# A change to a kernel

A Trainium2 kernel in raw Bass. Each change is traced through the code before it is run; then its result is given, and at the end why.

## The inputs

From the reference program:

~~~python
D_MODEL = 1024
BATCH = 1
SEQ = 1024
DEPTH = 2
D_MIX = D_MODEL
HEAD_DIM = 64
NSA_WIDTH = D_MIX // 2
CONV_WIDTH = D_MIX - NSA_WIDTH
N_HEADS = NSA_WIDTH // HEAD_DIM
N_KV = 2
GROUP = N_HEADS // N_KV
N_CONV_GROUPS = CONV_WIDTH // HEAD_DIM
KV_W = N_KV * HEAD_DIM
N_BRANCH = 3
ROT_DIM = HEAD_DIM // 4
ROPE_THETA = 500000.0
CMP_LEN = 32
CMP_STRIDE = 16
CMP_HIDDEN = 128
SEL_BLOCK = 64
N_SEL = 8
WINDOW = 512
Q_BLOCK = 64
CONV_K = 3
D_FF = 2816
EPS = 1e-6
N_IN = NSA_WIDTH + 6 * KV_W + N_HEADS * N_BRANCH + 3 * CONV_WIDTH
kernel_name = "hymba_nsa_shortconv_convffn_adaln"
_drawn_inputs = setup_inputs
def setup_inputs(seed: int = 0) -> dict:
    key = jax.random.key(seed)
    ks = jax.random.split(key, 24)
    f32 = jnp.float32
    def nrm(k, shape, scale):
        return jax.random.normal(k, shape, f32) * scale
    x = nrm(ks[0], (BATCH, SEQ, D_MODEL), 1.0)
    c = nrm(ks[1], (BATCH, D_MODEL), 1.0)
    offs = jax.random.randint(ks[2], (BATCH, 1), 0, 4096, dtype=jnp.int32)
    positions = (offs + jnp.arange(SEQ, dtype=jnp.int32)[None, :]).astype(jnp.int32)
    return {
        "x": x,
        "c": c,
        "positions": positions,
        "w_mod": nrm(ks[3], (DEPTH, D_MODEL, 6 * D_MODEL), 0.5 * D_MODEL ** -0.5),
        "b_mod": nrm(ks[4], (DEPTH, 6 * D_MODEL), 0.02),
        "norm1_g": 1.0 + nrm(ks[5], (DEPTH, D_MODEL), 0.02),
        "w_in": nrm(ks[6], (DEPTH, D_MODEL, N_IN), D_MODEL ** -0.5),
        "cmp_pe_k": nrm(ks[7], (DEPTH, CMP_LEN, HEAD_DIM), 0.1),
        "cmp_w1_k": nrm(ks[8], (DEPTH, CMP_LEN * HEAD_DIM, CMP_HIDDEN), (CMP_LEN * HEAD_DIM) ** -0.5),
        "cmp_w2_k": nrm(ks[9], (DEPTH, CMP_HIDDEN, HEAD_DIM), CMP_HIDDEN ** -0.5),
        "cmp_pe_v": nrm(ks[10], (DEPTH, CMP_LEN, HEAD_DIM), 0.1),
        "cmp_w1_v": nrm(ks[11], (DEPTH, CMP_LEN * HEAD_DIM, CMP_HIDDEN), (CMP_LEN * HEAD_DIM) ** -0.5),
        "cmp_w2_v": nrm(ks[12], (DEPTH, CMP_HIDDEN, HEAD_DIM), CMP_HIDDEN ** -0.5),
        "conv_w": nrm(ks[13], (DEPTH, CONV_K, CONV_WIDTH), CONV_K ** -0.5),
        "grp_g_attn": 1.0 + nrm(ks[14], (DEPTH, NSA_WIDTH), 0.02),
        "grp_g_conv": 1.0 + nrm(ks[15], (DEPTH, CONV_WIDTH), 0.02),
        "w_out": nrm(ks[16], (DEPTH, D_MIX, D_MODEL), D_MIX ** -0.5),
        "norm2_g": 1.0 + nrm(ks[17], (DEPTH, D_MODEL), 0.02),
        "ffn_up": nrm(ks[18], (DEPTH, D_MODEL, 2 * D_FF), D_MODEL ** -0.5),
        "ffn_conv": nrm(ks[19], (DEPTH, CONV_K, 2 * D_FF), CONV_K ** -0.5),
        "ffn_down": nrm(ks[20], (DEPTH, D_FF, D_MODEL), D_FF ** -0.5),
        "final_g": 1.0 + nrm(ks[21], (D_MODEL,), 0.02),
    }
def setup_inputs(seed=0):
    import zlib
    import numpy as np
    out = dict(_drawn_inputs(seed))
    spreads = {}
    factors = {'norm1_g': 4.631,
     'cmp_pe_k': 8.0,
     'grp_g_attn': 8.0,
     'grp_g_conv': 8.0,
     'norm2_g': 6.64,
     'final_g': 7.461,
     'cmp_pe_v': 2.969}
    for name, (base, spread) in spreads.items():
        noise = np.random.default_rng([zlib.crc32(name.encode()), seed]).standard_normal(out[name].shape)
        drawn = base * np.exp(spread * noise) if base else spread * noise
        out[name] = __import__('jax').numpy.asarray(drawn.astype(out[name].dtype))
    for name, factor in factors.items():
        out[name] = (out[name] * factor).astype(out[name].dtype)
    return out
~~~

## The kernel

This version passes the check below. Parts that the changes do not touch are left out, as marked.

~~~python
from contextlib import ExitStack
import concourse.bass as bass
from concourse import mybir
F32 = mybir.dt.float32
F32R = mybir.dt.float32r
BF16 = mybir.dt.bfloat16
I32 = mybir.dt.int32
ALU = mybir.AluOpType
ACT = mybir.ActivationFunctionType
AX = mybir.AxisListType.X
P = 128
D = 1024
KD = D // P
S = 1024
HS = 512
NT = S // P
DEPTH = 2
HD = 64
NH = 8
NKV = 2
NC = NH // NKV
DFF = 2816
NF = DFF // P
ROUNDS = ((0, 4), (4, 4), (8, 4), (12, 4), (16, 3), (19, 3))
NCMP = 63
NBLK = 16
# ... lines 27 to 37 left out
PB_MOD, P_N1, P_N2, P_GA, P_GC, P_CW, P_T2 = 0, 48, 56, 64, 68, 72, 84
P_T0, P_T1 = 128, 172
P_PEK, P_PEV = 216, 248
NPRM = 280
W_LAYER = 52
W_Q, W_K, W_C1, W_CV, W_WO, W_FF = 0, 2, 4, 8, 14, 18
W_ROUND = tuple(sum(nf + 2 for _, nf in ROUNDS[:r]) for r in range(len(ROUNDS)))
W_FFN = W_LAYER - W_FF
ADDED = KD * len(ROUNDS)
M_LAYER = 24
M_FIRST = 8
# ... lines 49 to 56 stand in the diff
    def inc(self, ins):
        ins.then_inc(self.sem, 1)
# ... lines 59 to 61 left out
    def enter(self, iv, per):
        self.stack.append((self.base, self.k, per))
        self.base, self.k = self.base + self.k + iv * per, 0
    def leave(self, n):
        base, k, per = self.stack.pop()
        assert self.k == per, f"{self.sem}: {self.k} increments in a body said to have {per}"
        self.base, self.k = base, k + n * per
# ... lines 69 to 83 left out
def build(nc, x, c, positions, w_mod, b_mod, norm1_g, w_in, cmp_pe_k, cmp_w1_k, cmp_w2_k, cmp_pe_v,
          cmp_w1_v, cmp_w2_v, conv_w, grp_g_attn, grp_g_conv, w_out, norm2_g, ffn_up, ffn_conv,
          ffn_down, final_g, k_f32, k_mask, out):
    with ExitStack() as ctx:
# ... lines 88 to 91 left out
        ps = ctx.enter_context(nc.psum_tensor("ps", [P, 8, HS], F32))
# ... lines 93 to 105 left out
        qT = big[:, 0:4, :]
# ... lines 107 to 110 left out
        mixc = big[:, 12:16, :]
# ... lines 112 to 120 left out
        gate = sb("gate", [P, NT, 3 * NH])
        wm = sb("wm", [P, 2, KD // 2, 2 * P])
        accm = sb("accm", [P, 2 * P])
        raw = sb("raw", [P, 2, S])
        sq = sb("sq", [P, 2, S])
        acc = sb("acc", [P, S])
        rt = sb("rt", [P, S])
        kf = sb("kf", [P, k_f32.shape[1]])
        kb = sb("kb", [P, k_mask.shape[1]], BF16)
        qs = sb("qs", [P, NC, P])
        prow = sb("prow", [P, 3, P])
        prm = sb("prm", [P, NPRM])
# ... lines 133 to 136 left out
        cact = sb("cact", [P, 3, KD])
# ... lines 138 to 142 left out
        sc = raw[:, 1, 0:512].rearrange("p (c g n) -> p c g n", g=2, n=HD)
        pc = raw[:, 1, 512:1024].rearrange("p (c g n) -> p c g n", g=2, n=HD)
# ... lines 145 to 147 left out
        imp = sb("imp", [P, 2, 2, NBLK])
        cmpa = raw[:, 0, 0:512].rearrange("p (g j i) -> p g j i", g=2, j=NBLK)
        cmpb = raw[:, 0, 512:1024].rearrange("p (g j i) -> p g j i", g=2, j=NBLK)
        rank = sb("rank", [P, 2, NBLK])
        selb = sb("selb", [P, 2, HD], BF16)
# ... lines 153 to 160 left out
        cmask = kf[:, 385:897].rearrange("p (t n) -> p t n", t=NT)
        keep = kf[:, 897:1153].rearrange("p (t a j) -> p t a j", t=NT, a=2)
        ltm = kf[:, 1153:1409].rearrange("p (j i) -> p j i", j=NBLK)
        identb = kb[:, 0:128]
# ... lines 165 to 168 left out
        pos_in = sem("pos_in")
# ... lines 170 to 175 left out
        cact_ready = sem("cact_ready")
# ... lines 177 to 182 left out
        w_used = [sem(f"w_used{i}") for i in range(2)]
        wm_in = [sem(f"wm_in{i}") for i in range(2)]
        wm_used = [sem(f"wm_used{i}") for i in range(2)]
        wv_in = sem("wv_in")
        w2_in = sem("w2_in")
        mod_done = sem("mod_done")
# ... lines 189 to 193 left out
        ss_done = sem("ss_done")
# ... lines 195 to 197 left out
        h_ready = sem("h_ready")
        pj_copied = sem("pj_copied")
        rot_done = sem("rot_done")
        rope_done = sem("rope_done")
# ... lines 202 to 213 left out
        qsc_ready = sem("qsc_ready")
        cs_done = sem("cs_done")
        cs_shifted = sem("cs_shifted")
        cs_exp = sem("cs_exp")
        pc_ready = sem("pc_ready")
# ... lines 219 to 221 left out
        oc_read = sem("oc_read")
        sel_ready = sem("sel_ready")
        selT_done = sem("selT_done")
        selT_ready = sem("selT_ready")
        mixc_ready = sem("mixc_ready")
# ... lines 227 to 242 left out
        u_ready = sem("u_ready")
        silu_ready = sem("silu_ready")
        w_high = [sem(f"w_high{i}") for i in range(2)]
        w_split = [sem(f"w_split{i}") for i in range(2)]
        h_high = sem("h_high")
# ... lines 248 to 261 left out
        def apart(eng):
            eng.sem_inc(waited, 1)
        @block.sync
        def _(sp):
            def load_mod(l, m, n):
                for b in range(2):
                    sp.wait_ge(wm_used[b], n + 1)
                    sp.dma_start(wm[:, b, :, :], w_mod[l, b * HS:b * HS + HS, bass.ds(m * P, 2 * P)].rearrange(
                        "(k p) f -> p k f", p=P)).then_inc(wm_in[b], 16)
            def load_w(slot, n, w, l, col, row0=0, nk=KD):
                sp.wait_ge(w_used[slot], n + 1)
                src = w[l, row0:row0 + nk * P, bass.ds(col, P)].rearrange("(k p) f -> p k f", p=P)
                sp.dma_start(wr[:, slot, 0:4, :], src[:, 0:4, :]).then_inc(w_in_sem[slot], 16)
                sp.dma_start(wr[:, slot, 4:nk, :], src[:, 4:nk, :]).then_inc(w_in_sem[slot], 16)
            sp.dma_start(crow[0:8, :], c.rearrange("o (k f) -> (o k) f", f=P)).then_inc(const_in, 16)
            sp.dma_start(crow[8:16, :], final_g.rearrange("(k f) -> k f", f=P)).then_inc(const_in, 16)
# ... lines 278 to 289 stand in the diff
                rows = [(0, PB_MOD, b_mod[l, :].rearrange("(r f) -> r f", f=P), 48),
# ... lines 291 to 307 left out
                ml, wl = l * M_LAYER + M_FIRST, l * W_LAYER
# ... lines 309 to 361 left out
            with sp.Fori(0, 4) as t:
                for s in range(2):
                    sp.wait_ge(fin_copied[s], t + 1)
                    sp.dma_start(out[0, bass.ds((t * 2 + s) * P, P), :], raw[:, s, :]).then_inc(out_done[s], 16)
            for s in range(2):
                sp.wait_ge(out_done[s], 16 * 4)
        @block.tensor
# ... lines 369 to 374 stand in the diff
            pe.sem_inc(pv_done, 1)
            pe.sem_inc(cs_done, 1)
            def mod_pair(n, col0):
                pe.wait_ge(wm_used[1], n + 2)
                for s in range(2):
# ... lines 380 to 391 stand in the diff
                    if after is not None:
                        after(hf)
            def sum_squares(n):
                pe.wait_ge(sq_added, n + 2)
                for hf in range(2):
                    mm = pe.matmul(ps[:, 4 + hf, :], ones, acc[:, hf * HS:hf * HS + HS], start=True, stop=True)
# ... lines 398 to 403 stand in the diff
                    pe.wait_ge(x_kept[s], t + 1)
                    for k in range(KD):
# ... lines 406 to 413 stand in the diff
                nk = len(tiles) * P
# ... lines 415 to 418 left out
                for b in range((nk + HS - 1) // HS):
# ... lines 420 to 429 left out
                    for m, (at, n, lhs, rhs) in enumerate(masks):
                        pe.matmul(bank[:, at:at + n], lhs, rhs, start=(m == 0), stop=False,
                                  skip_group_check=True)
# ... lines 433 to 461 left out
            with pe.Fori(0, DEPTH) as l:
# ... lines 463 to 520 left out
                pe.wait_ge(v_copied, l * NT + NT)
# ... lines 522 to 531 stand in the diff
                                for g in range(2):
                                    mm = pe.matmul(ps[:, 4 + g, cc * HD:cc * HD + HD],
# ... lines 534 to 547 stand in the diff
                                mm = pe.matmul(ps[64 * g:64 * g + 64, 4, :], vcN[64 * g:64 * g + 64, :],
# ... lines 549 to 575 stand in the diff
                        if not ends(i, last, j, 3):
                            scores(l, *ahead(i, c, last, j, 3))
# ... lines 578 to 590 left out
                with pe.Fori(0, 4) as t:
                    for s in range(2):
                        pe.wait_ge(wo_added, l * 8 + t * 2 + (s + 1))
                        pe.wait_ge(wo_in[s], l * 64 + t * 16 + 16)
                        gemm(s, wl + W_WO + t, lambda k: mixa[:, k, :] if k < 4 else mixc[:, k - 4, :],
                             ks=(4, 5, 6, 7, 0, 1, 2, 3),
                             before=lambda k: pe.wait_ge(mixa_ready, l * 4 + k + 1) if k < 4 else None)
                sum_squares(l * SQ_LAYER + SQ_FIRST + 12)
                def three(out, w, k, cols, hi, lo, first, last):
                    for m, (a, b) in enumerate(((w_hi, hi), (w_hi, lo), (w_lo, hi))):
# ... lines 601 to 606 stand in the diff
                        pe.wait_ge(w_split[s], l * W_FFN + t + (W_ROUND[r] + 1))
                        pe.wait_ge(u_ready, l * (2 * NF) + t * 2 + (2 * f0 + s + 1))
                        if s == 1 and r > 0:
                            pe.wait_ge(dn_added, l * ADDED + (KD * r + 2))
# ... lines 611 to 618 stand in the diff
                                mm.then_inc(w_used[s], 1)
                            elif s == 0 and pair is not None:
                                mod_pair(ml + 16 + pair, pair * 2)
                def down(r, t, s):
# ... lines 623 to 626 left out
                    for k, b in groups:
# ... lines 628 to 632 left out
                        if first and k == nf - 1 and b == 0:
                            pe.wait_ge(y_ready, l * NF + (f0 + nf + 1))
# ... lines 635 to 637 left out
                        if k == nf - 1:
# ... lines 639 to 647 stand in the diff
                        with pe.Fori(0, nf) as t:
                            up(r, t, t + 3 if r == 1 else None)
                    pe.wait_ge(y_ready, l * NF + (f0 + nf))
# ... lines 651 to 665 left out
        def _(act):
# ... lines 667 to 670 left out
            def slot(s):
# ... lines 672 to 678 left out
            def root(n):
                act.wait_ge(ms_ready, n + 1)
                act.activation(rt[:, :], rt[:, :], ACT.Sqrt).then_inc(rms_ready, 1)
# ... lines 682 to 699 left out
            def softmax(l, i, c, j):
                g, window = j % 2, j // 2
                nk = len(key_tiles(i, window)) * P
                n = l * JOBS + c * 4 + (16 * i + j)
                act.wait_ge(smax_ready, n + 1)
                if not (isinstance(c, int) and c == 0 and i == 0):
                    act.wait_ge(t_done, l * GROUPS + groups_before(i, c, j, 3) + 1)
                apart(act)
                act.activation(probs[:, j, 0:nk], slot(g)[:, 0:nk], ACT.Exp, bias=smax[:, g, 1:2], scale=SCALE,
                               accum_out=ssum[:, j:j + 1]).then_inc(p_ready, 1)
# ... lines 710 to 716 left out
            with act.Fori(0, DEPTH) as l:
# ... lines 718 to 744 left out
                with act.Fori(0, 2) as t:
                    for p in range(12):
                        n, m = p // 2, p // 2 // 3
                        mm = l * 4 + t * 2 + m
                        if p % 2:
# ... lines 750 to 753 left out
                            elif n % 3 == 1:
                                act.wait_ge(cv_prod, mm + 2)
                                apart(act)
                                act.activation(mixc[:, bass.ds(t * 2 + m, 1), :].rearrange("p a f -> p (a f)"),
                                               cprod, ACT.Identity,
                                               scale=prm[:, bass.ds(t * 2 + (P_CW + 8 + m), 1)]).then_inc(cv_tap, 1)
                            else:
                                square(mixc[:, bass.ds(t * 2 + m, 1), :].rearrange("p a f -> p (a f)"),
                                       m, sl + t * 2 + m, (cv_out, mm + 2))
                        u = l * NT + t * 4 + p // 3
# ... lines 764 to 782 stand in the diff
                        if not ends(i, last, j, 3):
# ... lines 784 to 808 left out
                for r, (f0, nf) in enumerate(ROUNDS):
                    last = r == len(ROUNDS) - 1
                    w0 = W_ROUND[r]
                    def up(t, width):
                        for s in range(2):
                            if s == 0:
                                act.wait_ge(prod_ready, l * NF + t + (f0 + 1))
                            act.wait_ge(w_used[s], wl + t + (W_FF + w0 + 2))
                            apart(act)
                            act.activation(raw[:, s, :], slot(s), ACT.Identity,
                                           scale=prm[:, bass.ds(t + (P_T2 + f0 + NF * s), 1)]).then_inc(u_tap, 1)
                            high_weights(s, t + (w0 + 1), width)
                        act.wait_ge(u_ready, l * (2 * NF) + t * 2 + (2 * f0 + 1 + 2))
                        act.wait_ge(y_ready, l * NF + t + (f0 + 1))
                        apart(act)
                        act.activation(sq[:, 0, :], raw[:, 0, :], ACT.Silu).then_inc(silu_ready, 1)
                        act.wait_ge(prod_ready, l * NF + t + (f0 + 2))
                        apart(act)
                        act.activation(y_hi[:, bass.ds(t, 1), :].rearrange("p a f -> p (a f)"), sq[:, 0, :],
                                       ACT.Copy).then_inc(y_high, 1)
# ... lines 829 to 840 left out
            for t in range(0, NT, 2):
# ... lines 842 to 844 left out
                act.activation(raw[:, 0, :], slot(0), ACT.Copy).then_inc(fin_copied[0], 1)
# ... lines 846 to 857 stand in the diff
                    w = wm[:, b, :, :]
                    steps = [(w, w, cact[:, 2, 4 * b:4 * b + 4].unsqueeze(2).to_broadcast([P, 4, 2 * P]), ALU.mult),
                             (w[:, 0:2, :], w[:, 0:2, :], w[:, 2:4, :], ALU.add)]
                    if b == 0:
                        steps += [(accm[:, :], w[:, 0, :], w[:, 1, :], ALU.add)]
                    else:
                        steps += [(w[:, 0, :], w[:, 0, :], w[:, 1, :], ALU.add),
                                  (accm[:, :], accm[:, :], w[:, 0, :], ALU.add)]
                    for dst, in0, in1, op in steps[:-1]:
                        summed.inc(pool.tensor_tensor(dst, in0, in1, op))
                        summed.wait()
                    if b == 1:
                        pool.wait_ge(wm_used[0], n + 2)
                    dst, in0, in1, op = steps[-1]
                    ins = pool.tensor_tensor(dst, in0, in1, op)
                    ins.then_inc(wm_used[b], 1)
# ... lines 874 to 878 left out
            def add(s, n, zeros):
                pool.wait_ge(sq_ready, n + 1)
                pool.wait_ge(sq_added, n + 2)
# ... lines 882 to 897 stand in the diff
                    mod_products(ml + t)
# ... lines 899 to 915 stand in the diff
                pool.wait_ge(ss_done, l * 4 + 2)
                apart(pool)
                def stage_queries(i, cc):
                    pool.wait_ge(s_done, l * JOBS + i * 16 + cc * 4 + 1)
                    pool.tensor_copy(qs[:, 0, :], qT[:, bass.ds(cc, 1), bass.ds(i * P, P)].rearrange(
                        "p a f -> p (a f)")).then_inc(qs_ready, 1)
                def add_attention(i):
                    pool.wait_ge(att_sq, l * NT + i + 1)
                    apart(pool)
                    pool.tensor_tensor(sq[:, 0, 0:256], sq[:, 0, 0:256], sq[:, 0, 256:512],
                                       ALU.add).then_inc(att_part, 1)
                    pool.wait_ge(att_part, l * NT + i + 1)
                    apart(pool)
                    pool.tensor_tensor(acc[:, bass.ds(i * P, P)], sq[:, 0, 0:128], sq[:, 0, 128:256],
                                       ALU.add).then_inc(att_added, 1)
                with pool.Fori(0, NC) as cc:
                    stage_queries(0, cc)
                with pool.Fori(0, NT - 1) as i:
                    with pool.Fori(0, NC) as cc:
                        stage_queries(i + 1, cc)
                    add_attention(i)
# ... lines 937 to 952 left out
                for r, (f0, nf) in enumerate(ROUNDS):
                    last = r == len(ROUNDS) - 1
                    def up(t, width):
                        for s in range(2):
                            if r < 2:
                                mod_products(ml + 16 + 4 * r + t, (s,))
                            low_weights(s, t + (W_ROUND[r] + 1), width)
                        low(y_lo[:, bass.ds(t, 1), :].rearrange("p a f -> p (a f)"), sq[:, 0, :],
                            y_hi[:, bass.ds(t, 1), :].rearrange("p a f -> p (a f)"),
                            y_high, l * NF + t + (f0 + 1), y_ready)
# ... lines 963 to 976 left out
        def _(dve):
# ... lines 978 to 991 left out
            def own(ins):
                v.inc(ins)
                v.wait()
            def slot(s):
# ... lines 996 to 1007 stand in the diff
            own(dve.memset(selb[:, :, :], 0.0))
# ... lines 1009 to 1031 left out
            def row_max(l, i, c, j):
                g = j % 2
                nk = len(key_tiles(i, j // 2)) * P
                dve.wait_ge(s_done, l * JOBS + c * 4 + (16 * i + j + 2))
                own(dve.tensor_reduce(smax[:, g, 0:1], slot(g)[:, 0:nk], AX, ALU.max))
                dve.tensor_scalar(smax[:, g, 1:2], smax[:, g, 0:1], -SCALE, None, ALU.mult).then_inc(smax_ready, 1)
            def normalise(l, i, c, j):
                g, window = j % 2, j // 2
                nk = len(key_tiles(i, window)) * P
                dve.wait_ge(p_ready, l * JOBS + c * 4 + (16 * i + j + 3))
                own(dve.tensor_scalar(rsum[:, 0, j:j + 1], ssum[:, j:j + 1], 1e-30, None, ALU.max))
                own(dve.reciprocal(rsum[:, 1, j:j + 1], rsum[:, 0, j:j + 1]))
                dve.tensor_scalar(probs[:, j, 0:nk], probs[:, j, 0:nk], rsum[:, 1, j:j + 1],
                                  gate[:, i, bass.ds(c * 3 + (12 * g + 1 + window), 1)],
                                  ALU.mult, ALU.mult).then_inc(pn_ready, 1)
            def finish_tile(l, i):
                dve.wait_ge(pv_done, l * JOBS + (16 * i + 16 + 1))
                dst = mixa[:, :, i * P:i * P + P]
                dve.tensor_tensor(dst, dst, ps[:, 6 + i % 2, :].rearrange("p (c q) -> p c q", q=P),
                                  ALU.add).then_inc(o_read, 1)
            with dve.Fori(0, DEPTH) as l:
                v.enter(l, VEC_LAYER)
# ... lines 1054 to 1060 stand in the diff
                                             in1=prm[:, P_N1:P_N1 + 8], op0=ALU.add, op1=ALU.mult))
                inverse_rms(l * 4, D)
                for k in range(KD):
                    dve.scalar_tensor_tensor(out=hT[:, k, :], in0=xT[:, k, :], scalar=gsc[:, 0, k:k + 1],
                                             in1=rt[:, :], op0=ALU.mult, op1=ALU.mult).then_inc(xn_ready, 1)
# ... lines 1066 to 1079 left out
                def add_positions(src, a, prm0):
                    for b in range(2):
                        ins = dve.tensor_tensor(
# ... lines 1083 to 1108 left out
                with dve.Fori(0, 2) as t:
                    v.enter(t, VEC_CONV)
                    def conv(n):
# ... lines 1112 to 1124 left out
                        elif n % 3 == 2:
                            dve.wait_ge(w_used[n % 2], wl + t * 3 + (W_CV + n // 2 + 2))
                            dve.tensor_tensor(dst, slot(n % 2), dst, ALU.mult).then_inc(cv_out, 1)
                    def bcast(a, n):
                        return a.unsqueeze(2).to_broadcast([P, NH, n])
                    def compressed_softmax(u):
# ... lines 1131 to 1140 stand in the diff
                                          ALU.subtract).then_inc(cs_shifted, 1)
                        dve.wait_ge(cs_exp, n + 1)
                        own(dve.tensor_reduce(cm[:, 0, :], flat(pc[:, :, :, :]), AX, ALU.add))
                        own(dve.tensor_scalar(cm[:, 1, :], cm[:, 0, :], 1e-30, None, ALU.max))
# ... lines 1145 to 1157 stand in the diff
                        own(dve.tensor_reduce(imp[:, 0, :, :].rearrange("p g j -> p (g j)"),
                                              pg[:, :, :].rearrange("p g (j a) -> p (g j) a", a=4), AX, ALU.add))
                        own(dve.tensor_tensor(imp[:, 0, :, 1:NBLK], imp[:, 0, :, 1:NBLK],
                                              pg[:, :, 3:60:4], ALU.add))
# ... lines 1162 to 1173 stand in the diff
                        dve.tensor_scalar(selb[:, :, 0:NBLK], rank[:, :, :], NSEL - 0.5, BIG,
                                          ALU.is_ge, ALU.mult).then_inc(sel_ready, 1)
                    def compressed_output(u):
                        n = l * NT + u
# ... lines 1178 to 1183 stand in the diff
                        if p % 2:
# ... lines 1185 to 1210 stand in the diff
                            row_max(l, *ahead(i, c, last, j, 3))
                        if not ends(i, last, j, 2):
                            normalise(l, *ahead(i, c, last, j, 2))
                for i in range(NT):
                    with dve.Fori(0, NC - 1) as cc:
# ... lines 1216 to 1221 stand in the diff
                for k in range(4):
                    dve.scalar_tensor_tensor(out=mixa[:, k, :], in0=mixa[:, k, :],
                                             scalar=prm[:, P_GA + k:P_GA + k + 1], in1=rt[:, :],
                                             op0=ALU.mult, op1=ALU.mult).then_inc(mixa_ready, 1)
# ... lines 1226 to 1232 left out
                def low_input(k):
                    dve.wait_ge(h_high, l * KD + k + 1)
                    dve.wait_ge(xn_ready, l * 16 + (8 + k + 1))
                    dve.scalar_tensor_tensor(out=h_lo[:, k, :], in0=hT[:, k, :], scalar=mod[:, 24 + k:25 + k],
                                             in1=h_hi[:, k, :], op0=ALU.add, op1=ALU.subtract).then_inc(h_ready, 1)
# ... lines 1238 to 1246 stand in the diff
                        for s in range(2):
                            dve.wait_ge(u_tap, l * (2 * NF) + t * 2 + (2 * f0 + s + 1))
                            for back, tap0 in ((1, P_T1), (2, P_T0)):
                                ins = dve.scalar_tensor_tensor(
# ... lines 1251 to 1297 left out
    cmask = np.where((np.arange(HD)[None, None, :] * 16 + 31 <= tok[:, :, None])
                     & (np.arange(HD) < NCMP)[None, None, :], 0.0, BIG).astype(f32)
# ... lines 1300 to 1334 left out
~~~

## The check

Each version is built for the chip and then run in the instruction-level simulator with its race detector on. The run must end, and the outputs must be finite and agree with the reference within bounds. A version can fail by a data race, a semaphore race, a deadlock, NaN or inf, wrong values, a read of memory that it has not written, or a refusal by the build. The simulator fills memory that was never written with NaN and refuses most reads of bytes that still belong to an earlier tile.

## Change 1, to the kernel above

~~~diff
--- before.py
+++ after.py
@@ -49,8 +49,8 @@
 JOBS = NT * NC * 4
 GROUPS = 192
 SQ_FIRST, SQ_LAYER = 8, 20
-VEC_CONV = 92
-VEC_LAYER = 656
+VEC_CONV = 72
+VEC_LAYER = 616
 class Chain:
     def __init__(self, eng, sem):
         self.eng, self.sem, self.base, self.k, self.stack = eng, sem, 0, 0, []
@@ -278,12 +278,13 @@
             sp.dma_start(kf[:, :], k_f32).then_inc(const_in, 16)
             sp.dma_start(hT[:, 0:2, :].rearrange("p k f -> p (k f)")[:, 0:k_mask.shape[1]],
                          k_mask).then_inc(const_in, 16)
+            sp.dma_start(sq[:, 0, :].bitcast(I32), positions.to_broadcast([P, S])).then_inc(pos_in, 16)
             with sp.Fori(0, 4) as t:
                 for s in range(2):
                     sp.wait_ge(x_kept[s], t + 1)
                     sp.dma_start(raw[:, s, :], x[0, bass.ds((t * 2 + s) * P, P), :]).then_inc(x_in[s], 16)
-            sp.dma_start(sq[:, 0, :].bitcast(I32), positions.to_broadcast([P, S])).then_inc(pos_in, 16)
-            with sp.Fori(0, M_FIRST) as t:
+                load_mod(0, t * 2, t)
+            with sp.Fori(4, M_FIRST) as t:
                 load_mod(0, t * 2, t)
             with sp.Fori(0, DEPTH) as l:
                 sp.wait_ge(prow_turned, l + 1)
@@ -369,6 +370,7 @@
         def _(pe):
             for s in range(2):
                 pe.sem_inc(w_used[s], 1)
+                pe.sem_inc(wm_used[s], 1)
             pe.sem_inc(prow_turned, 1)
             pe.sem_inc(mod_done, 1)
             pe.sem_inc(t_done, 1)
@@ -380,12 +382,14 @@
                     mm = pe.matmul(ps[:, 7, bass.ds(col0 + s, 1)], accm[:, s * P:s * P + P], ones[:, 0:1],
                                    start=True, stop=True)
                 mm.then_inc(mod_done, 1)
-            def gemm(slot, n, rhs, ks=range(KD), before=None, after=None):
+            def gemm(slot, n, rhs, ks=range(KD), before=None, during=None, after=None):
                 pe.wait_ge(w_in_sem[slot], (n + 1) * 32)
                 for hf in range(2):
                     for k in ks:
                         if before is not None and hf == 0:
                             before(k)
+                        if during is not None and k == 4:
+                            during(hf)
                         mm = pe.matmul(ps[:, 2 * slot + hf, :], wr[:, slot, k, :],
                                        rhs(k)[:, hf * HS:hf * HS + HS], start=(k == ks[0]), stop=(k == ks[-1]))
                     mm.then_inc((half_done, w_used)[hf][slot], 1)
@@ -398,6 +402,16 @@
                 mm.then_inc(ss_done, 1)
             pe.wait_ge(const_in, 64)
             pe.transpose(ps[:, 6, 0:16], crow[:, :], ident[0:16, 0:16]).then_inc(cst_turned, 1)
+            def first_pair(n):
+                for b in range(2):
+                    pe.wait_ge(wm_in[b], n * 16 + 16)
+                    for s in range(2):
+                        for k in range(KD // 2):
+                            mm = pe.matmul(ps[:, 7, bass.ds(n * 2 + s, 1)], wm[:, b, k, s * P:s * P + P],
+                                           cact[:, 2, 4 * b + k:4 * b + k + 1], start=(b == 0 and k == 0),
+                                           stop=(b == 1 and k == KD // 2 - 1), skip_group_check=True)
+                    mm.then_inc(wm_used[b], 1)
+            pe.wait_ge(cact_ready, 1)
             with pe.Fori(0, 4) as t:
                 for s in range(2):
                     pe.wait_ge(x_in[s], t * 16 + 16)
@@ -406,8 +420,9 @@
                         mm = pe.transpose(ps[:, 2 * s + k // 4, (k % 4) * P:(k % 4) * P + P],
                                           raw[:, s, k * P:k * P + P], ident)
                     mm.then_inc(x_turned, 1)
-            with pe.Fori(0, M_FIRST) as t:
-                mod_pair(t, t * 2)
+                first_pair(t)
+            with pe.Fori(4, M_FIRST) as t:
+                first_pair(t)
             def scores(l, i, c, j):
                 g, window = j % 2, j // 2
                 tiles = key_tiles(i, window)
@@ -522,10 +537,17 @@
                 pe.wait_ge(kvc_ready, l + 1)
                 apart(pe)
                 with pe.Fori(0, 2) as t:
-                    def compressed(p):
-                        u, step = p // 3, p % 3
+                    def turn_selection(u):
+                        n = l * NT + t * 4 + u
+                        pe.wait_ge(sel_ready, n + 1)
+                        pe.transpose(ps[:, 6, 0:HD].bitcast(BF16), selb[:, :, :].rearrange("p g n -> p (g n)"),
+                                     identb).then_inc(selT_done, 1)
+                    def compressed(p, middle):
+                        u, step = p // 3, (p % 3 if not middle else 3)
                         n = l * NT + t * 4 + u
                         if step == 0:
+                            if u:
+                                turn_selection(u - 1)
                             pe.wait_ge(qsc_ready, n + 1)
                             pe.wait_ge(oc_read, n + 1)
                             for cc in range(NC):
@@ -534,14 +556,14 @@
                                                    qs[64 * g:64 * g + 64, cc, :], kcT[64 * g:64 * g + 64, :],
                                                    start=True, stop=True)
                             mm.then_inc(cs_done, 1)
-                        elif step == 1:
+                        elif step == 3 and p % 3 == 2:
                             pe.wait_ge(pc_ready, n + 1)
                             pe.wait_ge(selT_ready, n + 1)
                             for cc in range(NC):
                                 mm = pe.transpose(ps[:, 6, cc * P:cc * P + P],
                                                   sc[:, cc, :, :].rearrange("p g n -> p (g n)"), ident)
                             mm.then_inc(pcT_done, 1)
-                        else:
+                        elif step == 2:
                             pe.wait_ge(pcT_ready, n + 1)
                             apart(pe)
                             for g in range(2):
@@ -549,27 +571,26 @@
                                                pcT[64 * g:64 * g + 64, :, :].rearrange("p c q -> p (c q)"),
                                                start=True, stop=True)
                             mm.then_inc(oc_done, 1)
-                            pe.wait_ge(sel_ready, n + 1)
-                            pe.transpose(ps[:, 6, 0:HD].bitcast(BF16),
-                                         selb[:, :, :].rearrange("p g n -> p (g n)"),
-                                         identb).then_inc(selT_done, 1)
                     for n in range(6):
                         free, count = ((cv_prod, 1), (cv_out, 1), (cc_copied, 1), (cv_prod, 2),
                                        (cv_out, 2), (cc_copied, 2))[n]
                         pe.wait_ge(free, l * 4 + t * 2 + count)
                         gemm(n % 2, wl + t * 3 + (W_CV + n // 2), lambda k: hT[:, k, :],
-                             after=lambda hf, n=n: compressed(2 * n + hf))
-                        if n < 4:
-                            mod_pair(ml + t * 4 + (8 + n), t * 8 + (32 + 2 * n))
-                pe.wait_ge(oc_read, l * NT + NT + 1)
-                sum_squares(l * SQ_LAYER + SQ_FIRST + 4)
+                             during=lambda hf, n=n: compressed(2 * n + hf, True),
+                             after=lambda hf, n=n: compressed(2 * n + hf, False))
+                        if 1 <= n < 5:
+                            mod_pair(ml + t * 4 + (7 + n), t * 8 + (30 + 2 * n))
+                    turn_selection(3)
                 pe.wait_ge(cv_out, l * 4 + 4 + 1)
                 pe.wait_ge(cv_prod, l * 4 + 4 + 1)
                 pe.wait_ge(selT_ready, l * NT + NT + 1)
                 pe.wait_ge(modB_read, l + 1)
+                pe.wait_ge(oc_read, l * NT + NT + 1)
+                for j in range(2):
+                    scores(l, 0, 0, j)
+                sum_squares(l * SQ_LAYER + SQ_FIRST + 4)
+                scores(l, 0, 0, 2)
                 pe.wait_ge(ms_ready, l * 4 + 2)
-                for j in range(3):
-                    scores(l, 0, 0, j)
                 turn(l, 0, 0, 0)
                 def steps(i, c, last):
                     for j in range(4):
@@ -601,6 +622,25 @@
                         mm = pe.matmul(out, a[:, w, k:k + P], b[:, cols], start=first and m == 0,
                                        stop=last and m == 2)
                     return mm
+                def up_first():
+                    for s in range(2):
+                        pe.wait_ge(w_split[s], l * W_FFN + 1)
+                        for k in range(KD):
+                            if s == 0:
+                                pe.wait_ge(h_high, l * KD + (k + 1))
+                            for w in (w_hi, w_lo):
+                                for hf in range(2):
+                                    pe.matmul(ps[:, 2 * s + hf, :], w[:, s, k * P:k * P + P],
+                                              h_hi[:, k, hf * HS:hf * HS + HS], start=(k == 0 and w is w_hi),
+                                              stop=False)
+                    for s in range(2):
+                        for k in range(KD):
+                            if s == 0:
+                                pe.wait_ge(h_ready, l * 16 + (8 + k + 1))
+                            for hf in range(2):
+                                mm = pe.matmul(ps[:, 2 * s + hf, :], w_hi[:, s, k * P:k * P + P],
+                                               h_lo[:, k, hf * HS:hf * HS + HS], start=False, stop=(k == KD - 1))
+                        mm.then_inc(w_used[s], 1)
                 def up(r, t, pair):
                     f0, nf = ROUNDS[r]
                     for s in range(2):
@@ -611,8 +651,6 @@
                         for hf in range(2):
                             cols = slice(hf * HS, hf * HS + HS)
                             for k in range(KD):
-                                if s == 0 and hf == 0 and r == 0 and isinstance(t, int):
-                                    pe.wait_ge(h_ready, l * 16 + (8 + k + 1))
                                 mm = three(ps[:, 2 * s + hf, :], s, k * P, cols, h_hi[:, k, :], h_lo[:, k, :],
                                            k == 0, k == KD - 1)
                             if hf == 1:
@@ -639,9 +677,14 @@
                             mm.then_inc((dn_done, w_used[s])[b], 1)
                 for r, (f0, nf) in enumerate(ROUNDS):
                     pe.wait_ge(dn_added, l * ADDED + (KD * r + (1 if r else 2)))
+                    if r == 0:
+                        pe.wait_ge(u_ready, l * (2 * NF) + 2)
                     apart(pe)
                     if r == 0 or r == 2:
-                        up(r, 0, 7 if r == 2 else None)
+                        if r == 0:
+                            up_first()
+                        else:
+                            up(r, 0, 7)
                         with pe.Fori(1, nf) as t:
                             up(r, t, t - 1 if r == 0 else None)
                     else:
@@ -764,19 +807,20 @@
                         if p % 3 == 0:
                             act.wait_ge(cs_shifted, u + 1)
                             act.activation(pc[:, :, :, :], sc[:, :, :, :], ACT.Exp, scale=SCALE).then_inc(cs_exp, 1)
-                        elif p % 3 == 1:
+                        elif p % 3 == 2:
                             act.wait_ge(pcT_done, u + 1)
                             act.activation(pcT[:, :, :].rearrange("p c q -> p (c q)"), ps[:, 6, :],
                                            ACT.Copy).then_inc(pcT_ready, 1)
-                root(l * 4 + 1)
                 def square_attention(i):
                     act.wait_ge(o_read, l * NT + (i + 2))
                     if i:
                         act.wait_ge(att_added, l * NT + i)
                     act.activation(sq[:, 0, 0:512].rearrange("p (c q) -> p c q", q=P), mixa[:, :, i * P:i * P + P],
                                    ACT.Square).then_inc(att_sq, 1)
-                for j in range(3):
-                    softmax(l, 0, 0, j)
+                softmax(l, 0, 0, 0)
+                softmax(l, 0, 0, 1)
+                root(l * 4 + 1)
+                softmax(l, 0, 0, 2)
                 keep_turned(l, 0, 0, 0)
                 def steps(i, c, last):
                     for j in range(4):
@@ -846,12 +890,11 @@
         @block.gpsimd
         def _(pool):
             pool.sem_inc(sq_added, 2)
-            for b in range(2):
-                pool.sem_inc(wm_used[b], 1)
             summed = Chain(pool, mod_part)
             def mod_products(n, halves=(0, 1)):
                 if 0 in halves:
                     pool.wait_ge(mod_done, n + 1)
+                n = n + M_FIRST
                 for b in halves:
                     pool.wait_ge(wm_in[b], n * 16 + 16)
                     apart(pool)
@@ -882,16 +925,11 @@
                 pool.wait_ge(acc_zero, zeros)
                 pool.tensor_tensor(acc[:, :], acc[:, :], sq[:, s, :], ALU.add).then_inc(sq_added, 1)
             zero(None)
-            pool.wait_ge(cact_ready, 1)
-            with pool.Fori(0, M_FIRST) as t:
-                summed.enter(t, 5)
-                mod_products(t)
-                summed.leave(M_FIRST)
             for k in range(KD):
                 add(k % 2, k, 1)
             with pool.Fori(0, DEPTH) as l:
                 summed.enter(l, 5 * M_LAYER)
-                sl, z, ml = l * SQ_LAYER + SQ_FIRST, l * 3, l * M_LAYER + M_FIRST
+                sl, z, ml = l * SQ_LAYER + SQ_FIRST, l * 3, l * M_LAYER
                 zero(l * 4 + 1)
                 with pool.Fori(0, 8) as t:
                     summed.enter(t, 5)
@@ -899,17 +937,15 @@
                     summed.leave(8)
                 with pool.Fori(0, 2) as t:
                     summed.enter(t, 5 * 4)
-                    for p in range(12):
-                        if p % 3 == 0:
-                            u = t * 4 + p // 3
-                            pool.wait_ge(cs_done, l * NT + u + 1)
-                            if p == 0:
-                                pool.wait_ge(rope_done, l * 14 + 14 + 1)
-                            pool.tensor_copy(qs[:, :, :], qT[:, :, bass.ds(u * P, P)]).then_inc(qsc_ready, 1)
-                        if p in (5, 11):
-                            add(p // 6, sl + t * 2 + p // 6, z + 2)
-                        if p in (0, 3, 6, 9):
-                            mod_products(ml + t * 4 + (8 + p // 3))
+                    for step in range(4):
+                        u = t * 4 + step
+                        pool.wait_ge(cs_done, l * NT + u + 1)
+                        if step == 0:
+                            pool.wait_ge(rope_done, l * 14 + 14 + 1)
+                        pool.tensor_copy(qs[:, :, :], qT[:, :, bass.ds(u * P, P)]).then_inc(qsc_ready, 1)
+                        mod_products(ml + t * 4 + (8 + step))
+                        if step >= 2:
+                            add(step - 2, sl + t * 2 + step - 2, z + 2)
                     summed.leave(2)
                 pool.wait_ge(cs_done, l * NT + NT + 1)
                 apart(pool)
@@ -996,12 +1032,16 @@
                 return ps[:, 2 * s:2 * s + 2, :].rearrange("p b f -> p (b f)")
             def at(t3, k):
                 return t3[:, bass.ds(k, 1), :].rearrange("p a f -> p (a f)")
-            def inverse_rms(n, count):
+            def mean_square(n, count):
                 dve.wait_ge(ss_done, n + 1)
                 dve.tensor_scalar(rt[:, :], ps[:, 4:6, :].rearrange("p b f -> p (b f)"), 1.0 / count, EPS,
                                   ALU.mult, ALU.add).then_inc(ms_ready, 1)
+            def invert(n):
                 dve.wait_ge(rms_ready, n + 1)
                 own(dve.reciprocal(rt[:, :], rt[:, :]))
+            def inverse_rms(n, count):
+                mean_square(n, count)
+                invert(n)
             dve.wait_ge(const_in, 64)
             own(dve.tensor_copy(kb[:, :], hT[:, 0:2, :].rearrange("p k f -> p (k f)")[:, 0:k_mask.shape[1]]))
             own(dve.memset(hid[:, :, :, :], 0.0))
@@ -1054,7 +1094,8 @@
                 wl, ml = l * W_LAYER, l * M_LAYER + M_FIRST
                 dve.wait_ge(prow_turned, l + 2)
                 own(dve.tensor_copy(prm[:, :], ps[:, 6, 0:NPRM]))
-                dve.wait_ge(mod_done, ml + 1)
+                dve.wait_ge(mod_done, l * M_LAYER + 1)
+                dve.wait_ge(wm_used[1], ml + 1)
                 dve.tensor_tensor(mod[:, 0:16], ps[:, 7, 0:16], prm[:, 0:16], ALU.add).then_inc(modA_read, 1)
                 dve.wait_ge(modA_read, l + 1)
                 own(dve.scalar_tensor_tensor(out=gsc[:, 0, :], in0=mod[:, 8:16], scalar=1.0,
@@ -1131,10 +1172,10 @@
                         n = l * NT + u
                         flat = lambda a: a.rearrange("p c g n -> p (c g) n")
                         dve.wait_ge(cs_done, n + 2)
-                        for g in range(2):
-                            own(dve.tensor_tensor(
-                                sc[:, :, g, :], ps[:, 4 + g, 0:256].rearrange("p (c n) -> p c n", n=HD),
-                                cmask[:, bass.ds(u, 1), :].to_broadcast([P, NC, HD]), ALU.add))
+                        own(dve.tensor_tensor(
+                            sc[:, :, :, :].rearrange("p c g n -> p g c n"),
+                            ps[:, 4:6, 0:256].rearrange("p g (c n) -> p g c n", n=HD),
+                            cmask[:, bass.ds(u, 1), :].unsqueeze(1).to_broadcast([P, 2, NC, HD]), ALU.add))
                         own(dve.tensor_reduce(cm[:, 0, :], flat(sc[:, :, :, :]), AX, ALU.max))
                         own(dve.tensor_scalar(cm[:, 1, :], cm[:, 0, :], BIG / 10, None, ALU.max))
                         dve.tensor_tensor(flat(sc[:, :, :, :]), flat(sc[:, :, :, :]), bcast(cm[:, 1, :], HD),
@@ -1145,13 +1186,9 @@
                         own(dve.reciprocal(cm[:, 2, :], cm[:, 1, :]))
                         own(dve.tensor_tensor(flat(pc[:, :, :, :]), flat(pc[:, :, :, :]), bcast(cm[:, 2, :], HD),
                                               ALU.mult))
-                        for g in range(2):
-                            gated = gate[:, bass.ds(u, 1), 12 * g:12 * g + 10:3].rearrange(
-                                "p a h -> p (a h)").unsqueeze(2).to_broadcast([P, NC, HD])
-                            ins = dve.tensor_tensor(sc[:, :, g, :], pc[:, :, g, :], gated, ALU.mult)
-                            if g == 0:
-                                own(ins)
-                        ins.then_inc(pc_ready, 1)
+                        gated = gate[:, bass.ds(u, 1), 0:22:3].rearrange(
+                            "p a (g c) -> p (a c) g", g=2).unsqueeze(3).to_broadcast([P, NC, 2, HD])
+                        dve.tensor_tensor(sc[:, :, :, :], pc[:, :, :, :], gated, ALU.mult).then_inc(pc_ready, 1)
                     def select_blocks(u):
                         own(dve.tensor_reduce(pg[:, :, :].rearrange("p g n -> p (g n)"),
                                               pc[:, :, :, :].rearrange("p c g n -> p (g n) c"), AX, ALU.add))
@@ -1162,12 +1199,12 @@
                         for a, op in ((0, ALU.mult), (1, ALU.add)):
                             own(dve.tensor_tensor(imp[:, 0, :, :], imp[:, 0, :, :],
                                                   keep[:, bass.ds(u, 1), a, :].to_broadcast([P, 2, NBLK]), op))
-                        for g in range(2):
-                            me = imp[:, 0, g, :].unsqueeze(2).to_broadcast([P, NBLK, NBLK])
-                            other = imp[:, 0, g, :].unsqueeze(1).to_broadcast([P, NBLK, NBLK])
-                            own(dve.tensor_tensor(cmpa[:, g, :, :], other, me, ALU.is_gt))
-                            own(dve.tensor_tensor(cmpb[:, g, :, :], other, me, ALU.is_equal))
-                            own(dve.tensor_tensor(cmpb[:, g, :, :], cmpb[:, g, :, :], ltm, ALU.mult))
+                        full = [P, 2, NBLK, NBLK]
+                        me = imp[:, 0, :, :].unsqueeze(3).to_broadcast(full)
+                        other = imp[:, 0, :, :].unsqueeze(2).to_broadcast(full)
+                        own(dve.tensor_tensor(cmpa, other, me, ALU.is_gt))
+                        own(dve.tensor_tensor(cmpb, other, me, ALU.is_equal))
+                        own(dve.tensor_tensor(cmpb, cmpb, ltm.unsqueeze(1).to_broadcast(full), ALU.mult))
                         own(dve.tensor_tensor(raw[:, 0, 0:512], raw[:, 0, 0:512], raw[:, 0, 512:1024], ALU.add))
                         own(dve.tensor_reduce(rank[:, :, :].rearrange("p g j -> p (g j)"),
                                               cmpa.rearrange("p g j i -> p (g j) i"), AX, ALU.add))
@@ -1178,6 +1215,8 @@
                         dve.wait_ge(oc_done, n + 1)
                         dve.tensor_copy(mixa[:, :, bass.ds(u * P, P)],
                                         ps[:, 4, :].rearrange("p (c q) -> p c q", q=P)).then_inc(oc_read, 1)
+                    def keep_selection(u):
+                        n = l * NT + u
                         dve.wait_ge(selT_done, n + 1)
                         dve.tensor_copy(at(selbT, u), ps[:, 6, 0:HD].bitcast(BF16)).then_inc(selT_ready, 1)
                     for p in range(12):
@@ -1185,26 +1224,26 @@
                             conv(p // 2)
                         u = t * 4 + p // 3
                         if p % 3 == 0:
+                            if p:
+                                keep_selection(u - 1)
                             compressed_softmax(u)
                             select_blocks(u)
                         elif p % 3 == 2:
                             compressed_output(u)
+                    keep_selection(u)
                     v.leave(2)
-                inverse_rms(l * 4 + 1, 512)
-                for k in range(4):
-                    dve.scalar_tensor_tensor(out=mixc[:, k, :], in0=mixc[:, k, :],
-                                             scalar=prm[:, P_GC + k:P_GC + k + 1], in1=rt[:, :],
-                                             op0=ALU.mult, op1=ALU.mult).then_inc(mixc_ready, 1)
-                dve.wait_ge(mod_done, ml + 16 + 1)
+                dve.wait_ge(mod_done, l * M_LAYER + 16 + 1)
                 dve.tensor_tensor(mod[:, 16:48], ps[:, 7, 16:48], prm[:, 16:48], ALU.add).then_inc(modB_read, 1)
                 dve.wait_ge(modB_read, l + 1)
                 own(dve.scalar_tensor_tensor(out=gsc[:, 1, :], in0=mod[:, 32:40], scalar=1.0,
                                              in1=prm[:, P_N2:P_N2 + 8], op0=ALU.add, op1=ALU.mult))
                 dve.wait_ge(oc_read, l * NT + NT + 1)
-                for j in range(3):
-                    row_max(l, 0, 0, j)
-                    if j:
-                        normalise(l, 0, 0, j - 1)
+                row_max(l, 0, 0, 0)
+                row_max(l, 0, 0, 1)
+                mean_square(l * 4 + 1, 512)
+                normalise(l, 0, 0, 0)
+                row_max(l, 0, 0, 2)
+                normalise(l, 0, 0, 1)
                 def steps(i, c, last):
                     for j in range(4):
                         if not ends(i, last, j, 3):
@@ -1216,6 +1255,12 @@
                         v.enter(cc, 12)
                         steps(i, cc, False)
                         v.leave(NC - 1)
+                    if i == 0:
+                        invert(l * 4 + 1)
+                        for k in range(4):
+                            dve.scalar_tensor_tensor(out=mixc[:, k, :], in0=mixc[:, k, :],
+                                                     scalar=prm[:, P_GC + k:P_GC + k + 1], in1=rt[:, :],
+                                                     op0=ALU.mult, op1=ALU.mult).then_inc(mixc_ready, 1)
                     steps(i, NC - 1, True)
                     finish_tile(l, i)
                 inverse_rms(l * 4 + 2, 512)
@@ -1238,9 +1283,8 @@
                 for k in range(KD):
                     dve.scalar_tensor_tensor(out=hT[:, k, :], in0=xT[:, k, :], scalar=gsc[:, 1, k:k + 1],
                                              in1=rt[:, :], op0=ALU.mult, op1=ALU.mult).then_inc(xn_ready, 1)
-                    if k:
-                        low_input(k - 1)
-                low_input(KD - 1)
+                for k in range(KD):
+                    low_input(k)
                 for r, (f0, nf) in enumerate(ROUNDS):
                     with dve.Fori(0, nf) as t:
                         v.enter(t, 2)
~~~

### Trace

**Step 1. The hunks, in order.**
- `VEC_CONV` 92 to 72, `VEC_LAYER` 656 to 616: counts of the DVE chain.
- Sync: the positions DMA into `sq[:, 0, :]` moves before the x loads. `load_mod(0, t * 2, t)` joins the x loop for t = 0..3; a loop does 4..7.
- PE prologue: `sem_inc(wm_used[s], 1)` moves here from pool.
- `gemm`: new `during` hook at k == 4.
- New `first_pair` (bank 7, `wm`, `cact`), replacing `mod_pair` for the first eight pairs.
- PE compressed attention: `turn_selection` is delayed to the next u, and the pcT transposes move to mid-gemm. All use bank 6.
- PE: `scores` 0 and 1 come before `sum_squares`; `mod_pair` runs for n = 1..4.
- PE FFN: `up_first`, with hi and lo passes in banks 0..3.
- ACT: the pcT copy moves to p % 3 == 2; `root` moves after two softmaxes.
- Pool: the first products are removed, `n = n + M_FIRST`, `ml` becomes relative, and the conv loop is reshaped.
- DVE: `inverse_rms` is split; `wm_used[1]` gets a wait; softmax, gating and ranking operate on both g together; `keep_selection` is delayed; the mixc scaling moves after three cc trips of i = 0; `low_input` gets its own loop.

**Step 2. Chain counts.** Per u, the mask add loses one `own`, gating loses one, and ranking goes from 6 to 3. That is 5 fewer. Four u per trip gives 20: 92 - 20 = 72. Two trips give 40: 656 - 40 = 616. `invert` keeps its single `own` and sits outside the cc `enter`. The constants agree.

**Step 3. Modulation semaphores.** `load_mod` n waits `wm_used[b] >= n + 1`. The initial value is 1, and `first_pair(n)` adds 1 to each b, giving 9 after n = 7. Pool's first product has relative n = 0: it waits `mod_done >= 1` (initial), then absolute n = 8 waits `wm_in[b] >= 144`. That load itself needed `wm_used[b] >= 9`, so pool increments follow the PE ones. Its inner wait `wm_used[0] >= n + 2` = 10 is met by its own b = 0 increment. DVE waits `mod_done >= l * 24 + 1` and `wm_used[1] >= ml + 1`, which is 9 at l = 0 and 33 at l = 1. Both are reachable: 8 + 24 + 1 = 33. In the conv phase n = 1..4 gives pairs 8..11 and columns 32..38 at t = 0, and 12..15 with columns 40..46 at t = 1. These match the old mapping.

**Step 4. Does the prologue deadlock?** PE now waits `cact_ready` before turning x. The instructions producing `cact` are left out, so whether they follow an x wait cannot be read. The sync loop itself is sound: trip t needs `wm_used >= t + 1`, supplied by `first_pair(t - 1)`, which needs x of trip t - 1 only.

**Step 5. Does `first_pair` accumulate what it should?** The order for n = 0 is b outer, s middle, k inner, with `start=(b == 0 and k == 0)`.
- b = 0, s = 0, k = 0: start, column 0. Bits of bank 7 are cleared, column 0 is overwritten and its bit set. k = 1..3 add.
- b = 0, s = 1, k = 0: start again, column 1. The Trainium skill's PSUM page says a starting matmul clears the written bits over the whole 2 KiB bank for the quadrants it writes, not only over its output. The output has 128 partitions, so all four quadrants are cleared, and column 0's bit is now clear. Its data stays. k = 1..3 add into column 1.
- b = 1, s = 0, k = 0: start is False, column 0. The bit is clear, so this overwrites. The sum over k-tiles 0..3 is lost. k = 1..3 add to the new value.
- b = 1, s = 1, k = 0..3: column 1's bit is still set, so these add. Column 1 is complete.

Could anything set column 0's bit again between the halves? The only PE work there is the s = 1 group and a wait on `wm_in[1]`, so nothing does. `skip_group_check=True` silences a group check and leaves the bits as they are. The old `mod_pair` used one matmul per column with start and stop both true, so it never held two groups open.

At n = 3 columns 6 and 7 behave the same, and at n = 7 columns 14 and 15. Every even column of 0..15 holds only half its contraction.

**Step 6. Where does it go?** DVE reads `ps[:, 7, 0:16]` into `mod[:, 0:16]`. Columns 8..15 feed `gsc` through `1 + scale`; the others serve as the first-norm shift. With w_mod scaled 0.5 / sqrt(1024) and silu of unit c, missing half the 1024 terms changes a modulation by roughly 0.2 typical, on half the feature blocks of layer 0. The values remain finite, because the overwrite uses loaded `wm` and ready `cact`. Layer 1's columns come through `mod_pair` and are complete, but its input is already off.

**Step 7. Bank 6 order.** `turn_selection(u - 1)` comes after oc(u - 1), which waited `pcT_ready`, so ACT's read is complete. DVE's `keep_selection(u - 1)` reads before the next transposes, which wait `selT_ready >= n + 1`. No conflict there. For t's last u, PE calls `turn_selection(3)` and DVE `keep_selection(u)`. PE at p = 5 needs `pc_ready` of u = 1, which DVE issues at its p = 3 after `cs_done`, so no cycle appears.

**Step 8. New DVE operands.** The mask add has one PSUM input, `ps[:, 4:6, 0:256]`, and three free dimensions. `gate[..., 0:22:3]` selects 0, 3, ..., 21, eight values, equal to 12g + 3c. `cmpa` and `cmpb` with both g write raw columns 0..511 and 512..1023. These shapes agree.

**Step 9. Pool and the score hand-over.** Step 2 of the pool's conv loop handles its copy and product before `add(0)`; ACT's square there belongs to p = 5 and is reachable. Product 8 + step needs the preceding `mod_pair`, which for steps 1 to 3 is issued after gemm n = step. PE's `scores` 0 and 1 use banks 0 and 2 after `cv_out` and `cv_prod`; `sum_squares` uses 4 and 5 after `oc_read`. `mean_square` follows both row maxima, and `turn` waits `ms_ready`. This holds.

**Step 10. `up_first`.** Each of the four banks has exactly one start (k = 0, w_hi), and each bank has one group. The lo pass adds afterwards with bits set. Unlike `first_pair`, no second start falls in the same bank. `h_high` is waited at s = 0 for every k, and `h_ready` before each `h_lo` read. `low_input` waits `xn_ready` and `h_high`, neither of which depends on it in the printed lines.

**Step 11. Weighing.** The overwrite in `first_pair` occurs on every schedule, since it follows PE program order. The only open place ahead of it is the unseen producer of `cact_ready`; nothing printed makes that a cycle. The forecast is a completed run with finite but wrong output, caused by the second start in bank 7 discarding the first half of every even modulation column.

Verdict before the run: it gives wrong values (chance of passing: 4 in 100).

### Result

The version deadlocked.

~~~text
DeadlockException: Deadlock detected!
simulate(): machine quiescent with 6 timeline(s) still parked — deadlock:
  Core 0: PL waits for PE, PE waits for PL.
  The program has branches, so an instruction said to be still to come may never run.
  Core 0: PL is stuck at I-10903 (EventSemaphore): ss_done (Sem133) is 1 and must be >= 2. PE I-1453 (Matmult, kernel.py:401) adds 1 on each pass of its loop, and PE is stuck in that loop at I-15592; 4 more instructions would add to it.
  Core 0: PE is stuck at I-15592 (FusedRegOps, just before kernel.py:446): qs_ready (Sem166) is 0 and must be >= 1. PL I-10918 (TensorCopy, kernel.py:956) would add 1, but comes 5 instructions after I-10903, where PL is stuck; 1 more instruction would add to it.
  Core 0: ACT is stuck at I-8179 (EventSemaphore, just before kernel.py:751): smax_ready (Sem168) is 0 and must be >= 1. DVE I-12687 (TensorScalarPtr, kernel.py:1077) would add 1, but comes 2 instructions after I-12683, where DVE is stuck; 63 more instructions would add to it.
  Core 0: DVE is stuck at I-12683 (TensorReduce, kernel.py:1076): s_done (Sem167) is 1 and must be >= 2. PE I-2366 (Matmult, kernel.py:448) would add 1, but comes 2 instructions after I-15592, where PE is stuck; 127 more instructions would add to it.
  Core 0: SP is stuck at I-15473 (FusedRegOps, just before kernel.py:342): w_used0 (Sem119) is 15 and must be >= 16. PE I-1522 (Matmult, kernel.py:393) adds 1 on each pass of its loop, and PE is stuck in that loop at I-15592; 30 more instructions would add to it.
~~~

## Trying a fix

Pool holds at `ss_done` 1, needing 2, and PE at `qs_ready` 0, needing 1. The change puts `scores` 0 and 1 before `sum_squares(l * SQ_LAYER + SQ_FIRST + 4)`, which adds the missing `ss_done`; Pool's `stage_queries(0, cc)`, which adds `qs_ready`, stays behind the wait for it. DVE (`s_done` 1 of 2), ACT and SP only follow. That wait is there for Pool's overwrite of `acc` in `add_attention`; staging writes only `qs`, already covered by `cs_done`. So the wait belongs after the first staging loop, which keeps the new order on PE. Separately, step 5 found that `first_pair` opens column 1 before column 0 is complete. Its start clears the bank's bits and column 0 later overwrites its half. Each column's eight matmuls have to run before another start in that bank.

~~~diff
--- before.py
+++ after.py
@@ -404,12 +404,14 @@
             pe.transpose(ps[:, 6, 0:16], crow[:, :], ident[0:16, 0:16]).then_inc(cst_turned, 1)
             def first_pair(n):
-                for b in range(2):
-                    pe.wait_ge(wm_in[b], n * 16 + 16)
-                    for s in range(2):
+                for s in range(2):
+                    for b in range(2):
+                        if s == 0:
+                            pe.wait_ge(wm_in[b], n * 16 + 16)
                         for k in range(KD // 2):
                             mm = pe.matmul(ps[:, 7, bass.ds(n * 2 + s, 1)], wm[:, b, k, s * P:s * P + P],
                                            cact[:, 2, 4 * b + k:4 * b + k + 1], start=(b == 0 and k == 0),
                                            stop=(b == 1 and k == KD // 2 - 1), skip_group_check=True)
-                    mm.then_inc(wm_used[b], 1)
+                        if s == 1:
+                            mm.then_inc(wm_used[b], 1)
             pe.wait_ge(cact_ready, 1)
             with pe.Fori(0, 4) as t:
@@ -950,6 +952,4 @@
                 pool.wait_ge(cs_done, l * NT + NT + 1)
                 apart(pool)
-                pool.wait_ge(ss_done, l * 4 + 2)
-                apart(pool)
                 def stage_queries(i, cc):
                     pool.wait_ge(s_done, l * JOBS + i * 16 + cc * 4 + 1)
@@ -967,4 +967,6 @@
                 with pool.Fori(0, NC) as cc:
                     stage_queries(0, cc)
+                pool.wait_ge(ss_done, l * 4 + 2)
+                apart(pool)
                 with pool.Fori(0, NT - 1) as i:
                     with pool.Fori(0, NC) as cc:
~~~

Pool can stage the first query, so PE reaches `sum_squares` and supplies `ss_done` before any attention sum overwrites `acc`. In `first_pair` each half still raises `wm_used[b]` once, after its last read, so the counts stay the same, and no column is open when the next one starts. The remaining risk is a race or deadlock in later parts that never ran, such as `up_first`, the late `mixc` scaling or left-out waits. Passing seems more likely than not. Chance of passing: 77 in 100.

The patched version passed the check.

The pass confirms that the wait can follow the first staging loop; the patched version was not run on a chip. The patch cures the cycle and keeps the new PE order. The `first_pair` hunks were not run alone, so that fault stays unproven by a run. They give up an overlap: `wm_used[0]` now rises only after both halves of `wm` have arrived. Starting only the first matmul of a pair would keep it.

## Why change 1 failed

The rule comes from code and message: each engine stays at an unmet wait, and each increment here lies behind the other's wait. Before the change `sum_squares` was issued before the scores, so the Pool wait was harmless. A chip would hang too, since the Trainium skill's page on debugging hangs names unsatisfiable semaphore waits as a cause.

For the second fault the PSUM page's rule decides: a start clears written bits over the whole bank in the quadrants it writes, so a sum needs all its matmuls before another start in that bank and those quadrants. The old `mod_pair` held one group at a time.

The trace in hindsight. Step 9 went wrong. It checked "PE's `scores` 0 and 1" against the banks, `cv_out` and `cv_prod`, ended "This holds", and never asked who stages `qs`. Pool's `pool.wait_ge(ss_done, l * 4 + 2)`, printed two lines above `stage_queries`, was not quoted in any step. That function ends in `.then_inc(qs_ready, 1)`, and the diff showed the scores overtaking `sum_squares`. The PE wait on `qs_ready` is left out, but the staging semaphore could have little use unless the scores waited for it. Step 11 looked for a hang only ahead of the overwrite, at the `cact_ready` producer. The cycle lies after the prologue, so its forecast of a completed run was false.

Step 5's fault is a real second one by the PSUM page. The patched version does not have it, because it finishes each column before the next one starts. No run shows the wrong values, since the deadlock came before any output was compared. The counts in steps 2 and 3 stand.

To carry over. When one engine's work is reordered past an increment, list every wait on that semaphore on the other engines, and check that nothing queued behind such a wait feeds the work that was moved ahead.
